# A change to a kernel

A Trainium2 kernel in raw Bass. Each change is traced through the code before it is run; then its result is given, and at the end why.

## The inputs

From the reference program:

~~~python
D_MODEL = 1024
BATCH = 1
SEQ = 512
DEPTH = 1
CTX_LEN = 256
GRID_W = 64
HEAD_DIM = 128
N_Q_HEADS = D_MODEL // HEAD_DIM
N_KV_HEADS = N_Q_HEADS // 4
GQA_GROUP = N_Q_HEADS // N_KV_HEADS
ROPE_AXIS_DIM = HEAD_DIM // 2
ROPE_THETA = 10000.0
Q_BLOCK = 128
CONV_DIM = D_MODEL
CONV_WIDTH = 31
PEER_HEADS = 8
PEER_N_KEYS = 128
PEER_EXPERTS = PEER_N_KEYS * PEER_N_KEYS
PEER_TOPK = 16
PEER_KEY_DIM = 256
PEER_HALF = PEER_KEY_DIM // 2
PEER_CHUNK = 128
N_MOD = 6
EPS = 1e-6
Q_W = N_Q_HEADS * HEAD_DIM
KV_W = N_KV_HEADS * HEAD_DIM
IN_SPLITS = (Q_W, Q_W + KV_W, Q_W + 2 * KV_W, Q_W + 2 * KV_W + 2 * CONV_DIM, Q_W + 2 * KV_W + 2 * CONV_DIM + D_MODEL)
IN_W = IN_SPLITS[-1] + D_MODEL
DEPTH_2 = 2
CHUNK = 64
CONV_CH = 512
CONV_WIDTH_2 = 3
GLA_HEADS = 4
GLA_DK = 64
GLA_DV = 128
GLA_KW = GLA_HEADS * GLA_DK
GLA_VW = GLA_HEADS * GLA_DV
GATE_RANK = 16
GATE_NORMALIZER = 16.0
GATE_LOG_MIN = -1.0
MIX_WIDTH = CONV_CH + GLA_VW
D_FF = 2816
N_EXPERTS = 8
TOP_K = 2
def setup_inputs(seed=0):
    out = dict(first_inputs(seed))
    for name, value in second_inputs(seed + 1).items():
        if name != "x":
            out[name + "_2"] = value
    return out
def setup_inputs(seed=0):
    import zlib
    import numpy as np
    out = dict(_drawn_inputs(seed))
    spreads = {}
    factors = {'ctx': 3.351,
     'b_mod': 2.731,
     'q_norm_g': 8.0,
     'k_norm_g': 8.0,
     'conv_b': 7.305,
     'conv_ln_b': 8.0,
     'gk_b_2': 8.0,
     'gla_norm_w_2': 8.0}
    for name, (base, spread) in spreads.items():
        noise = np.random.default_rng([zlib.crc32(name.encode()), seed]).standard_normal(out[name].shape)
        drawn = base * np.exp(spread * noise) if base else spread * noise
        out[name] = __import__('jax').numpy.asarray(drawn.astype(out[name].dtype))
    for name, factor in factors.items():
        out[name] = (out[name] * factor).astype(out[name].dtype)
    return out
~~~

## The kernel

This version passes the check below. Parts that the changes do not touch are left out, as marked.

~~~python
from contextlib import ExitStack, contextmanager
import numpy as np
import concourse.bass as bass
from concourse import mybir
F32 = mybir.dt.float32
U32 = mybir.dt.uint32
I32 = mybir.dt.int32
F32R = mybir.dt.float32r
ACT = mybir.ActivationFunctionType
ALU = mybir.AluOpType
AX = mybir.AxisListType
ds = bass.ds
P = 128
D = 1024
KT = D // P
T = 512
TT = T // P
# ... lines 18 to 28 left out
GH, GDK, GDV, GCH = 4, 64, 128, 64
NCH = T // GCH
CONV2 = 4
TAPS2 = 3
FF = 2816
FT = FF // P
NE = 8
EPS, LN_EPS = 1e-6, 1e-5
ALPHA = 4.0 ** 0.25
SLOTS = 4
# ... lines 39 to 47 left out
ROWS = 20
# ... lines 49 to 61 left out
VECTORS = {}
def _vector_columns():
    at = 0
# ... lines 65 to 70 left out
        VECTORS[name] = (at, width)
# ... lines 72 to 76 left out
    at = 0
# ... lines 78 to 85 left out
        self.sem, self.base = sem, 0
    def at(self, n):
        return self.base + n
    def close(self, n):
        self.base += n
# ... lines 91 to 97 left out
class Program:
# ... lines 99 to 103 left out
        self.used = 0
    def sb(self, name, shape, dt=F32, scope=None):
        return (scope or self.ctx).enter_context(self.nc.sbuf_tensor(name, shape, dt))
    def ps(self, name, shape, dt=F32):
        return self.ctx.enter_context(self.nc.psum_tensor(name, shape, dt))
    def sig(self, name):
        if name not in self.signals:
            self.signals[name] = Signal(self.ctx.enter_context(self.nc.semaphore(name)))
        return self.signals[name]
    def vec(self, name, i=0, n=1):
        at, _ = VECTORS[name]
        return self.vectors[:, ds(at + i, n)]
    def const(self, name, rows=P, a=0, b=None):
        at, w = CONSTS[name]
        return self.consts[0:rows, at + a:at + (w if b is None else b)]
# ... lines 119 to 148 left out
    def slabs(self, pe, first, n, product, every=1):
# ... lines 150 to 184 left out
    def round_slab(self, act, s, base, i):
        rounded = self.sig("slab_rounded")
        act.wait_ge(self.landed[(base + i) % SLOTS], 16 * ((base + i) // SLOTS + 1))
        if i >= 2:
            act.wait_ge(self.slab_used, base + i - 1)
        act.activation(s.high[:, i % 2, :], self.ring[(base + i) % SLOTS][:, 0:D], ACT.Copy).then_inc(rounded.sem, 1)
    def split_slabs(self, pool, s, base, n):
        rounded, split = self.sig("slab_rounded"), self.sig("slab_split")
        for i in range(n):
            pool.wait_ge(rounded.sem, rounded.at(i + 1))
            pool.tensor_tensor(s.low[:, i % 2, :], self.ring[(base + i) % SLOTS][:, 0:D], s.high[:, i % 2, :].bitcast(F32),
                               ALU.subtract).then_inc(split.sem, 1)
    def round_source(self, act, s, src):
        rounded = self.sig("h_rounded")
        for k in range(KT):
            act.activation(s.hhigh[:, k, :], src[:, k, :], ACT.Copy).then_inc(rounded.sem, 1)
    def split_source(self, dve, s, src):
        rounded, split = self.sig("h_rounded"), self.sig("h_split")
        for k in range(KT):
            dve.wait_ge(rounded.sem, rounded.at(k + 1))
            dve.tensor_tensor(s.hlow[:, k, :], src[:, k, :], s.hhigh[:, k, :].bitcast(F32), ALU.subtract).then_inc(split.sem, 1)
    def fine(self, pe, s, offset=0, source=None, ready=0):
        split, h_split = self.sig("slab_split"), self.sig("h_split")
        hhigh, hlow = (s.hhigh, s.hlow) if source is None else source
# ... lines 209 to 219 left out
    def close_split(self, slabs, sources=1):
# ... lines 221 to 228 left out
    def normalise(self, src, width, eps, outs, centre=False, also=None, averages=True):
        nc, squares = self.nc, self.squares
        squared, summed, rooted, inverted = (self.sig(n) for n in ("squared", "summed", "rooted", "inverted"))
        centred, averaged, scaled, normed = (self.sig(n) for n in ("centred", "averaged", "scaled", "normed"))
        total = self.side[:, 0, 0:width]
        mean = self.side[:, 1, 0:width]
        root, inv = self.stat[:, 0, 0:width], self.stat[:, 1, 0:width]
        ones = self.const("ones")
# ... lines 237 to 274 left out
            def _(pe):
                if centre and averages:
                    for k in range(KT):
                        mm = pe.matmul(mean, ones, src[:, k, 0:width], start=k == 0, stop=k == KT - 1)
                    mm.then_inc(averaged.sem, 1)
                if also is not None:
                    also[1](pe)
                for k in range(KT):
                    pe.wait_ge(squared.sem, squared.at(k + 1))
                    mm = pe.matmul(total, ones, squares[:, k, 0:width], start=k == 0, stop=k == KT - 1)
                mm.then_inc(summed.sem, 1)
# ... lines 286 to 294 left out
    def norm_act(self, act, s, eps, scale, bias):
        squared, summed, rooted, centred = (self.sig(n) for n in ("squared", "summed", "rooted", "centred"))
        scaled, normed, rounded = (self.sig(n) for n in ("scaled", "normed", "h_rounded"))
# ... lines 298 to 300 left out
        act.wait_ge(summed.sem, summed.at(1))
        act.activation(self.stat[:, 0, :], self.side[:, 0, :], ACT.Sqrt, bias=self.eps[eps], scale=1.0 / D).then_inc(rooted.sem, 1)
        for k in range(KT):
            act.wait_ge(scaled.sem, scaled.at(k + 1))
            act.activation(self.h[:, k, :], self.x[:, k, :], ACT.Identity, scale=scale(k), bias=bias(k)).then_inc(normed.sem, 1)
            act.activation(s.hhigh[:, k, :], self.x[:, k, :], ACT.Identity, scale=scale(k), bias=bias(k)).then_inc(rounded.sem, 1)
    def norm_dve(self, dve, s, gain, bias, scale, shift):
        centred, rooted, inverted, scaled = (self.sig(n) for n in ("centred", "rooted", "inverted", "scaled"))
        normed, rounded, split, folded = (self.sig(n) for n in ("normed", "h_rounded", "h_split", "folded"))
        dve.tensor_tensor(s.fold[:, 0, :], gain, scale, ALU.mult).then_inc(folded.sem, 1)
        dve.tensor_tensor(s.fold[:, 1, :], bias, scale, ALU.mult).then_inc(folded.sem, 1)
# ... lines 312 to 315 left out
        dve.wait_ge(rooted.sem, rooted.at(1))
        dve.reciprocal(self.stat[:, 1, :], self.stat[:, 0, :]).then_inc(inverted.sem, 1)
        dve.wait_ge(inverted.sem, inverted.at(1))
        dve.wait_ge(folded.sem, folded.at(3))
        for k in range(KT + 1):
            if k < KT:
                dve.tensor_tensor(self.x[:, k, :], self.x[:, k, :], self.stat[:, 1, :], ALU.mult).then_inc(scaled.sem, 1)
            if k:
                dve.wait_ge(normed.sem, normed.at(k))
                dve.wait_ge(rounded.sem, rounded.at(k))
                dve.tensor_tensor(s.hlow[:, k - 1, :], self.h[:, k - 1, :], s.hhigh[:, k - 1, :].bitcast(F32), ALU.subtract).then_inc(split.sem, 1)
    def spin(self, pe, n):
        for _ in range(n):
            pe.matmul(self.side[:, 3, 0:2 * P], self.const("ones"), self.consts[:, 0:2 * P], start=True, stop=True)
    def norm_pe(self, pe):
        squared, summed = self.sig("squared"), self.sig("summed")
        self.spin(pe, 4)
        for k in range(KT):
            pe.wait_ge(squared.sem, squared.at(k + 1))
# ... lines 335 to 352 stand in the diff
            pe.wait_ge(self.taken, self.used + j - SLOTS + 1)
            product(j, j).then_inc(self.slab_used, 1)
    def close_norm(self):
        for name, n in (("centred", KT), ("squared", KT), ("summed", 1), ("rooted", 1), ("inverted", 1), ("scaled", KT), ("normed", KT), ("folded", 3)):
            self.sig(name).close(n)
    def fetch_row(self, eng, s, rows, columns, n):
        j = n % ROW_SLOTS
        landed, dotted = self.sig(f"row_slab_landed{j}"), self.sig("row_dotted")
        if n >= ROW_SLOTS:
            eng.wait_ge(dotted.sem, dotted.at(n - ROW_SLOTS + 1))
# ... lines 363 to 366 left out
        at = s.mring[n % ROW_SLOTS]
        dve.tensor_tensor_reduce(at, at, cond, 1.0, 0.0, ALU.mult, ALU.add, out).then_inc(dotted.sem, 1)
    def add_bias(self, dve, out, bias, n):
        dotted, biased = self.sig("row_dotted"), self.sig("mod_biased")
        dve.wait_ge(dotted.sem, dotted.at(n))
        dve.tensor_tensor(out, out, bias, ALU.add).then_inc(biased.sem, 1)
# ... lines 373 to 378 left out
    def second_gains(self, dve, layer):
        at = layer * NMOD
        self.add_bias(dve, self.mod2[:, at:at + NMOD], self.vec("ada_b", at, NMOD), NMOD)
        for n, part in enumerate((1, 2, 4, 5)):
            dve.tensor_scalar(self.cooked[:, 3 + 4 * layer + n, :], self.mod2[:, at + part * KT:at + (part + 1) * KT],
                              1.0, None, ALU.add).then_inc(self.sig("cooked").sem, 1)
    def gain_of(self, dve, row, at, name):
        cooked = self.sig("cooked")
        dve.scalar_tensor_tensor(self.cooked[:, row, :], at, 1.0, self.vec(name, 0, KT), ALU.add, ALU.mult).then_inc(cooked.sem, 1)
    def begin(self, s):
        nc, d, sig = self.nc, self.d, self.sig
        ready, loaded, arrived = sig("cond_ready"), sig("loaded"), sig("x_loaded")
        squared, summed, rooted, inverted = sig("squared"), sig("summed"), sig("rooted"), sig("inverted")
        scaled, normed, cooked, biased = sig("scaled"), sig("normed"), sig("cooked"), sig("mod_biased")
# ... lines 393 to 399 left out
        with nc.Block() as block:
            @block.sync
            def _(sp):
                self.issue(sp, MODS + SLOTS)
            @block.scalar
            def _(act):
                act.dma_start(self.vectors[:], d["vectors"]).then_inc(sig("vectors_loaded").sem, 16)
# ... lines 407 to 422 left out
                for n, (src, squares, width) in enumerate(sources):
                    for k in range(KT):
                        act.wait_ge(scaled.sem, scaled.at(KT * n + k + 1))
                        act.activation(outs[n][:, k, 0:width], squares[:, k, 0:width], ACT.Identity, scale=self.cooked[:, n, k:k + 1],
                                       bias=self.mod[:, k, n:n + 1]).then_inc(normed.sem, 1)
                act.wait_ge(sig("small_loaded").sem, sig("small_loaded").at(16))
            @block.tensor
            def _(pe):
# ... lines 431 to 436 left out
                def square_sum(n):
                    src, squares, width = sources[n]
# ... lines 439 to 450 left out
            def _(dve):
                def inverse(n):
                    src, squares, width = sources[n]
                    dve.wait_ge(rooted.sem, rooted.at(n + 1))
                    dve.reciprocal(inverses[n], roots[n]).then_inc(inverted.sem, 1)
                def products(n):
                    src, squares, width = sources[n]
# ... lines 458 to 483 left out
        side_ready, side_taken = self.sig("side_ready"), self.sig("side_taken")
        base, KV = self.used, 4
        fine, N = base + KV, 40
        added, averaged = self.sig("x_summed"), self.sig("averaged")
        with nc.Block() as block:
            @block.sync
            def _(sp):
                self.issue(sp, base + KV + N + SLOTS)
# ... lines 492 to 506 left out
                pe.matmul(self.side[:, 2, :], self.const("ones"), s.sum[:], start=True, stop=True).then_inc(averaged.sem, 1)
# ... lines 508 to 590 left out
        base = self.used
# ... lines 592 to 594 left out
        centred, squared, rooted, inverted, scaled, normed = (self.sig(n) for n in ("centred", "squared", "rooted", "inverted", "scaled", "normed"))
        root, inv, mean = self.stat[:, 0, :], self.stat[:, 1, :], self.side[:, 2, :]
        with self.nc.Block() as block:
            @block.sync
            def _(sp):
                for row, who in enumerate((0, 2)):
                    sp.dma_start(self.crow[:, row, :], self.d["cond"][:, who, :]).then_inc(second.sem, 16)
                self.issue(sp, base + KT + SLOTS)
# ... lines 603 to 621 left out
                act.wait_ge(self.sig("summed").sem, self.sig("summed").at(1))
# ... lines 623 to 649 left out
        for signal in (centred, squared, scaled, normed):
# ... lines 651 to 658 left out
    def attend(self, s):
        sig = self.sig
        squared, summed, rooted, inverted = sig("h_squared"), sig("h_summed"), sig("h_rooted"), sig("h_inverted")
        tabled, turned, products, rotated = sig("q_staged"), sig("h_turned"), sig("h_products"), sig("h_rotated")
        lined, spread, normed, ranked = sig("diagonal"), sig("side_ready"), sig("h_normed"), sig("cond_ready")
        scored, topped, biased = sig("scored"), sig("topped"), sig("biased")
        powered, inverse, probable = sig("powered"), sig("inverse"), sig("probable")
        flipped, moved_a, moved_b = sig("flipped"), sig("moved_a"), sig("moved_b")
        weighted, kept = sig("weighted"), sig("kept")
        scale = float(P) ** -0.5
        TILES = HEADS * TT
        KEYS = KV_HEADS * TT + KV_HEADS * CTX // P
        flat = lambda tile: tile.rearrange("p a n -> p (a n)")
        sums = self.side[:, 0, 0:KEYS + TILES]
# ... lines 673 to 685 left out
            def _(sp):
                sp.dma_start(self.x[:], self.d["x"]).then_inc(sig("x_again").sem, 16)
                sp.wait_ge(sig("x_again").sem, sig("x_again").at(16))
# ... lines 689 to 710 left out
                        mm = pe.transpose(flips(st // 4)[:, st % 4, :], s.p[:, n % 2, st * P:(st + 1) * P], self.const("ident"))
# ... lines 712 to 757 left out
                    act.activation(s.diag[:, c, :], self.const("ident"), ACT.Copy, scale=s.inv[:, c:c + 1]).then_inc(lined.sem, 1)
# ... lines 759 to 853 left out
        for signal in (scored, topped, biased, powered, inverse, probable, flipped, moved_a, moved_b):
# ... lines 855 to 870 left out
        base = self.used
        merged, squared, summed = self.sig("merged"), self.sig("squared"), self.sig("summed")
# ... lines 873 to 876 left out
            def _(sp):
                self.issue(sp, base + 2 * KT + SLOTS)
# ... lines 879 to 930 left out
    def flip_tiles(self, src, dst, to_natural, after=None, ahead=False):
        flipped, copied = self.sig("tiles_flipped"), self.sig("tiles_copied")
# ... lines 933 to 939 left out
                def _(sp):
                    self.issue(sp, self.used + SLOTS)
# ... lines 942 to 951 left out
                        mm = pe.transpose(at, tile, self.const("ident"))
# ... lines 953 to 970 left out
        chain, soft = self.sig("pick_chain"), self.sig("soft_chain")
# ... lines 972 to 1036 left out
        sig, d = self.sig, self.d
        row_used, coefficient = sig("row_used"), sig("coefficient")
        pe_used, lined, gelued = sig("pe_row_used"), sig("diagonal"), sig("gelued")
        soft, powered, weighted = sig("soft_chain"), sig("w_powered"), sig("h_inverted")
        keyed, scored, staged = sig("keys_loaded"), sig("key_scored"), sig("key_staged")
        rooted, inverted, scaled, normed = sig("rooted"), sig("inverted"), sig("scaled"), sig("normed")
        flipped, y_copied, y_flipped, y_added = sig("tiles_flipped"), sig("row_added"), sig("x_flipped"), sig("merged")
        y_squared, y_summed, y_rooted, y_scaled = sig("h_squared"), sig("h_summed"), sig("h_rooted"), sig("h_normed")
        summed, chain, post = sig("summed"), sig("pick_chain"), sig("residual_chain")
        landed = [sig(f"row_landed{j}") for j in range(ROWS)]
        base, n = self.used, 2 * PH
# ... lines 1048 to 1051 left out
        sums, y_turned, total = flat(self.side[:, 0:2, :]), self.side[:, 2:4, :], self.side[:, 2, 0:P]
# ... lines 1053 to 1068 left out
            def _(sp):
                sp.dma_start(s.keys, d["keys"]).then_inc(keyed.sem, 16)
                self.issue(sp, base + n + SLOTS)
# ... lines 1072 to 1172 left out
                def line(g, j):
                    number = PTOP * g + j
                    if number >= DIAGS:
                        act.wait_ge(pe_used.sem, pe_used.at(number - DIAGS + 1))
                    act.activation(s.diag[:, number % DIAGS, :], self.const("ident"), ACT.Copy, scale=s.coef[:, g % 2, j:j + 1]).then_inc(lined.sem, 1)
# ... lines 1178 to 1302 left out
        for j, signal in enumerate(landed):
            signal.close(16 * len([row for row in consumer if row % ROWS == j]))
        for signal in (row_used, pe_used, lined):
            signal.close(PTOP * HEADS_ALL)
        for signal in (coefficient, gelued, soft, powered, weighted):
# ... lines 1308 to 1317 left out
        for signal in (flipped, y_copied, y_flipped, y_squared, y_summed, y_rooted, y_scaled):
# ... lines 1319 to 1322 left out
    def mix_in(self, s, layer, gain=None, bias=None, gains=None, biases=None, scale=None, shift=None):
        base = self.used
        sig = self.sig
        chain, low, gate, split = sig("mix_chain"), sig("low"), sig("decay"), sig("slab_split")
        N, QK, V = 24, 16, 20
        with self.nc.Block() as block:
            @block.sync
            def _(sp):
                self.issue(sp, base + N + SLOTS)
# ... lines 1332 to 1361 left out
            def _(pool):
                self.split_slabs(pool, s, base, N)
# ... lines 1364 to 1408 left out
            def _(dve):
# ... lines 1410 to 1431 left out
                dve.wait_ge(gate.sem, gate.at(2))
                dve.scalar_tensor_tensor(s.b[:], s.z[:], -1.0, s.z[:], ALU.mult, ALU.max).then_inc(gate.sem, 1)
                dve.wait_ge(gate.sem, gate.at(5))
# ... lines 1435 to 1439 left out
                dve.tensor_tensor(s.z[:].rearrange("p a (n c) -> p (a n) c", c=GCH),
                                          chunks[:, :, GCH - 1:GCH].to_broadcast([P, 2 * NCH, GCH]), chunks, ALU.subtract).then_inc(gate.sem, 1)
                dve.wait_ge(self.taken, base + 16)
                dve.wait_ge(gate.sem, gate.at(9))
                step(dve.scalar_tensor_tensor(s.qk[:, 0:2, :], s.qk[:, 0:2, :], float(GDK) ** -0.5, s.eb[:], ALU.mult, ALU.mult))
                step(dve.tensor_tensor(s.enb[:], s.enb[:], s.qk[:, 2:4, :], ALU.mult))
                step(dve.tensor_tensor(s.kout[:], s.z[:], s.qk[:, 2:4, :], ALU.mult))
                s.steps = n[0]
        chain.close(s.steps)
        low.close(3)
        gate.close(9)
        self.close_split(N)
# ... lines 1452 to 1469 stand in the diff
                    mm.then_inc(flipped.sem, 1)
                for h in range(GH):
                    pe.wait_ge(masked.sem, masked.at(h + 1))
                    for t in range(TT):
                        at = slice(t * P, (t + 1) * P)
# ... lines 1475 to 1512 stand in the diff
                    dve.wait_ge(flipped.sem, flipped.at(p + 1))
                    for r in range(2):
                        dve.tensor_scalar(s.kon[:, r, p, :], self.side[:, p, :], half[:, r:r + 1], None, ALU.mult).then_inc(parted.sem, 1)
# ... lines 1516 to 1601 stand in the diff
    def dense_up(self, s, gain, bias, gains, biases, scale, shift):
        base = self.used
        made, halved, done = self.sig("hidden_made"), self.sig("hidden_rounded"), self.sig("hidden_split")
        N = 2 * FT
        with self.nc.Block() as block:
            @block.sync
            def _(sp):
                self.issue(sp, base + N + SLOTS)
            @block.tensor
            def _(pe):
                self.norm_pe(pe)
                self.fine_pair(pe, s)
                self.fine_rest(pe, s)
                self.slabs(pe, SLOTS, N - SLOTS, self.fine(pe, s, SLOTS, ready=None))
            @block.gpsimd
            def _(pool):
                self.split_slabs(pool, s, base, N)
            @block.scalar
            def _(act):
                def high(f):
                    act.wait_ge(made.sem, made.at(f + 1))
                    act.activation(s.hidden[0][:, f, :], s.ab[2 * (f % 2)], ACT.Copy).then_inc(halved.sem, 1)
# ... lines 1624 to 1626 left out
                for i in range(N):
                    f, part = divmod(i, 2)
                    act.wait_ge(self.slab_used, base + i + 1)
# ... lines 1630 to 1633 left out
                    act.activation(s.ab[2 * (f % 2) + part], self.bank[:, i % SLOTS, :], ACT.Copy if part else ACT.Silu).then_inc(self.taken, 1)
# ... lines 1635 to 1640 left out
            def _(dve):
                def low(f):
                    dve.wait_ge(halved.sem, halved.at(f + 1))
                    dve.tensor_tensor(s.hidden[1][f], s.ab[2 * (f % 2)], s.hidden[0][:, f, :].bitcast(F32), ALU.subtract).then_inc(done.sem, 1)
                self.norm_dve(dve, s, gains, biases, scale, shift)
                for f in range(FT):
                    dve.wait_ge(self.taken, base + 2 * f + 2)
                    dve.tensor_tensor(s.ab[2 * (f % 2)], s.ab[2 * (f % 2)], s.ab[2 * (f % 2) + 1], ALU.mult).then_inc(made.sem, 1)
                    low(f)
        for signal in (made, halved, done):
# ... lines 1651 to 1654 left out
    def dense_down(self, s, gain):
        base, N, WIDTH = self.used, 2 * KT, HALF_FT * P
        columns = list(range(NMOD, 2 * NMOD))
        each = NMOD // KT
        chain, rounded, split = self.sig("residual_chain"), self.sig("slab_rounded"), self.sig("slab_split")
        second, ready = self.sig("second_cond"), self.sig("cond_ready")
        x_summed, averaged = self.sig("x_summed"), self.sig("averaged")
        with self.nc.Block() as block:
            @block.sync
            def _(sp):
                sp.dma_start(self.crow[:, 1, :], self.d["cond"][:, 2, :]).then_inc(second.sem, 16)
                self.issue(sp, base + N + SLOTS)
# ... lines 1667 to 1680 left out
                pe.matmul(self.side[:, 1, :], self.const("ones"), s.sum[:], start=True, stop=True).then_inc(averaged.sem, 1)
            @block.gpsimd
            def _(pool):
                for i in range(N):
                    pool.wait_ge(rounded.sem, rounded.at(i + 1))
                    pool.tensor_tensor(s.low[:, i % 2, :], self.ring[(base + i) % SLOTS][:, 0:WIDTH], s.high[:, i % 2, :].bitcast(F32),
                                       ALU.subtract).then_inc(split.sem, 1)
            @block.scalar
            def _(act):
                def round_slab(i):
                    act.wait_ge(self.landed[(base + i) % SLOTS], 16 * ((base + i) // SLOTS + 1))
                    if i >= 2:
                        act.wait_ge(self.slab_used, base + i - 1)
                    act.activation(s.high[:, i % 2, :], self.ring[(base + i) % SLOTS][:, 0:WIDTH], ACT.Copy).then_inc(rounded.sem, 1)
# ... lines 1695 to 1736 left out
        sig, d = self.sig, self.d
        centred, squared, summed, rooted = sig("centred"), sig("squared"), sig("summed"), sig("rooted")
        inverted, scaled, normed = sig("inverted"), sig("scaled"), sig("normed")
        flipped, copied, stored = sig("tiles_flipped"), sig("tiles_copied"), sig("tokens_stored")
        routed, member, ranked, chain = sig("routed"), sig("member"), sig("ranked"), sig("route_chain")
        weights, numbered, marked, placed = sig("route_exp"), sig("numbered"), sig("places_marked"), sig("slots_placed")
        at = 2 * KT * 16
        FLIPS = TT * KT // 4
        total, mean = self.side[:, 0, :], self.side[:, 1, :]
        root, inv = self.stat[:, 0, :], self.stat[:, 1, :]
# ... lines 1747 to 1749 left out
            def _(sp):
                for t in range(TT):
                    sp.wait_ge(copied.sem, copied.at(TT + t + 1))
                    sp.dma_start(s.tokens[t * P:(t + 1) * P, :], s.hn[:, t, :]).then_inc(stored.sem, 16)
                sp.wait_ge(stored.sem, stored.at(16 * TT))
# ... lines 1755 to 1909 left out
            def _(pool):
                pool.iota(s.token[:], pattern=[[0, TOP2], [P, TT]], base=0, channel_multiplier=1).then_inc(numbered.sem, 1)
# ... lines 1912 to 1930 left out
        sig, d = self.sig, self.d
        used, gathered, numbered = sig("moe_used"), sig("slots_gathered"), sig("slots_numbered")
        flipped, x_rounded, ready = sig("x_flipped"), sig("x_rounded"), sig("x_ready")
# ... lines 1934 to 1962 left out
            def _(sp):
                def slabs(of, column):
                    e = sp.value_load(s.owner[0:1, ds(column, 1)], min_val=0, max_val=NE - 1)
                    for i in range(MOE_SLABS):
                        sp.wait_ge(split.sem, split.at(MOE_SLABS * of["step"] + i + 1))
                        if i == s.kept_over:
                            sp.wait_ge(x_kept.sem, x_kept.at(16 * TT))
                        sp.dma_start(s.wring[i % MOE_SLOTS], weights[ds(e * MOE_SLABS + i, 1)].rearrange("a p n -> (a p) n")
                                     ).then_inc(landed[i % MOE_SLOTS].sem, 16)
                with sp.Fori(0, DOUBLES) as i:
                    slabs(single(i), i + DOUBLES)
                    slabs(double(i), i)
                for j in range(TAILS):
                    slabs(tail(j), 2 * DOUBLES + j)
# ... lines 1977 to 2074 left out
                def round_slab(step, i):
                    act.wait_ge(landed[i % MOE_SLOTS].sem, landed[i % MOE_SLOTS].at(16 * (PER * step + i // MOE_SLOTS + 1)))
                    act.wait_ge(used.sem, used.at(MOE_SLABS * step + i + 1))
                    act.activation(s.high[:, i % ROUNDED, :], s.wring[i % MOE_SLOTS], ACT.Copy).then_inc(rounded.sem, 1)
# ... lines 2079 to 2207 left out
            def _(sp):
                sp.dma_start(s.xn, s.kept_x.rearrange("(t p) n -> p t n", p=P)).then_inc(back.sem, 16)
                sp.dma_start(s.last, self.d["last"]).then_inc(loaded.sem, 16)
                for t in range(TT):
                    sp.wait_ge(scaled.sem, scaled.at(t + 1))
                    sp.dma_start(self.d["out"][t * P:(t + 1) * P, :], s.y[:, t, :]).then_inc(done.sem, 16)
                sp.wait_ge(done.sem, done.at(16 * TT))
            @block.gpsimd
            def _(pool):
                for t in range(TT):
                    for c in range(TOP2):
                        j = c * TT + t
                        pool.indirect_dma_start(out=s.rows[:, j, :], out_offset=None, in_=s.slots_y,
                                                in_offset=bass.IndirectOffsetOnAxis(ap=s.slot[:, j:j + 1], axis=0)).then_inc(rows[j].sem, 16)
            @block.tensor
            def _(pe):
                for k in range(KT):
                    pe.wait_ge(lined.sem, lined.at(k + 1))
                    mm = pe.matmul(gain[:, k * P:(k + 1) * P], self.const("ones"), s.diag[:, k, :], start=True, stop=True)
                mm.then_inc(spread.sem, 1)
# ... lines 2228 to 2284 left out
    def build(self):
        nc, d = self.nc, self.d
        with self.ctx:
# ... lines 2288 to 2313 left out
                def _(dve):
                    dve.memset(eps[:, 0:1], EPS)
                    dve.memset(eps[:, 1:2], LN_EPS)
                    dve.memset(eps[:, 2:3], 1.0)
# ... lines 2318 to 2419 left out
            for layer in range(2):
                with ExitStack() as scope:
# ... lines 2422 to 2431 left out
                    with ExitStack() as inner:
# ... lines 2433 to 2437 left out
                        s.hhigh = self.over(f"mix_hhigh{layer}", self.squares, [P, KT, T])
                        s.hlow = self.sb(f"mix_hlow{layer}", [P, KT, T], F32R, scope=inner)
                        s.high = self.sb(f"mix_high{layer}", [P, 2, D], F32R, scope=inner)
                        s.low = self.sb(f"mix_low{layer}", [P, 2, D], F32R, scope=inner)
                        if layer:
                            s.fold = self.sb("mix_fold", [P, 2, KT], scope=inner)
                            self.mix_in(s, layer, vec("ln2_g"), vec("ln2_b"), self.vec("ln2_g", 0, KT), self.vec("ln2_b", 0, KT),
                                        self.cooked[:, 7, :], self.mod2[:, NMOD:NMOD + KT])
                        else:
                            self.mix_in(s, layer)
                    with ExitStack() as inner:
# ... lines 2449 to 2466 stand in the diff
                        class s:
                            pass
                        s.hidden = (self.sb("hidden_high", [P, FT, T], F32R, scope=scope),)
                        hidden_low = self.sb("hidden_low", [P, FT, T], F32R, scope=scope)
                        s.hidden += ([hidden_low[:, f, :] for f in range(FT)],)
                        with ExitStack() as inner:
                            own = self.sb("ffn_ab", [P, 2, T], scope=inner)
                            s.ab = [self.stat[:, 0, :], self.stat[:, 1, :], own[:, 0, :], own[:, 1, :]]
                            s.high = self.sb("ffn_high", [P, 2, D], F32R, scope=inner)
                            s.low = self.sb("ffn_low", [P, 2, D], F32R, scope=inner)
                            s.hhigh = self.over("ffn_hhigh", self.squares, [P, KT, T])
# ... lines 2478 to 2568 left out
            def _(sp):
                sp.dma_start(out, ap).then_inc(sem, 16)
                sp.wait_ge(sem, 16)
# ... lines 2572 to 2577 left out
def _mixer(w):
    slabs = _slabs(w[:, 0:24 * P], W_IN2_ORDER)
# ... lines 2580 to 2673 left out
~~~

## The check

Each version is built for the chip and then run in the instruction-level simulator with its race detector on. The run must end, and the outputs must be finite and agree with the reference within bounds. A version can fail by a data race, a semaphore race, a deadlock, NaN or inf, wrong values, a read of memory that it has not written, or a refusal by the build. The simulator fills memory that was never written with NaN and refuses most reads of bytes that still belong to an earlier tile.

## Change 1, to the kernel above

~~~diff
--- before.py
+++ after.py
@@ -335,18 +335,21 @@
             mm = pe.matmul(self.side[:, 0, :], self.const("ones"), self.squares[:, k, :], start=k == 0, stop=k == KT - 1)
         mm.then_inc(summed.sem, 1)
         self.spin(pe, 16)
+    def fine_chunk(self, pe, s, k):
+        h_split = self.sig("h_split")
+        pe.wait_ge(h_split.sem, h_split.at(k + 1))
+        at = slice(k * P, (k + 1) * P)
+        for slot in range(2):
+            for n, (w, x) in enumerate(((s.high, s.hhigh), (s.low, s.hhigh), (s.high, s.hlow))):
+                mm = pe.matmul(self.bank[:, slot, :], w[:, slot, at], x[:, k, :], start=k == 0 and n == 0, stop=k == KT - 1 and n == 2)
+            if k == KT - 1:
+                mm.then_inc(self.slab_used, 1)
     def fine_pair(self, pe, s):
-        split, h_split = self.sig("slab_split"), self.sig("h_split")
+        split = self.sig("slab_split")
         pe.wait_ge(self.taken, self.used - SLOTS + 2)
         pe.wait_ge(split.sem, split.at(2))
         for k in range(KT):
-            pe.wait_ge(h_split.sem, h_split.at(k + 1))
-            at = slice(k * P, (k + 1) * P)
-            for slot in range(2):
-                for n, (w, x) in enumerate(((s.high, s.hhigh), (s.low, s.hhigh), (s.high, s.hlow))):
-                    mm = pe.matmul(self.bank[:, slot, :], w[:, slot, at], x[:, k, :], start=k == 0 and n == 0, stop=k == KT - 1 and n == 2)
-                if k == KT - 1:
-                    mm.then_inc(self.slab_used, 1)
+            self.fine_chunk(pe, s, k)
     def fine_rest(self, pe, s):
         product = self.fine(pe, s, ready=None)
         for j in range(2, SLOTS):
@@ -1452,18 +1455,32 @@
         if layer:
             self.close_norm()
         self.used += N
-    def linear_attention(self, s, layer):
+    def attend_linearly(self, s, layer, gain):
+        base = self.used
         sig = self.sig
-        masked, scored, weighed = sig("k_masked"), sig("gla_scored"), sig("gla_weighed")
-        flipped, parted, added, chain = sig("kout_flipped"), sig("kout_parted"), sig("kv_made"), sig("state_chain")
+        flipped, masked, scored, weighed, parted = sig("kout_flipped"), sig("k_masked"), sig("gla_scored"), sig("gla_weighed"), sig("kout_parted")
+        added, chain = sig("kv_made"), sig("state_chain")
         made, squared, summed, rooted = sig("o_made"), sig("o_squared"), sig("o_summed"), sig("o_rooted")
-        oc = sig("o_chain")
+        oc, lined, spread = sig("o_chain"), sig("diagonal"), sig("side_ready")
+        rounded, split, slab_split = sig("h_rounded"), sig("h_split"), sig("slab_split")
+        moved, x_summed, averaged = sig("residual_chain"), sig("x_summed"), sig("averaged")
         half = self.const("half")
         qin = s.qk[:, 0:2, :]
         PAIRS = GH // 2
+        EACH = NCH // 2 + NCH - 2
+        sums = self.bank[:, 2, 0:GH * TT]
+        inverse = lambda h: self.bank[:, 3 - h % 2, :]
         with self.nc.Block() as block:
+            @block.sync
+            def _(sp):
+                self.issue(sp, base + KT + SLOTS)
             @block.tensor
             def _(pe):
+                def spread_inverse(h):
+                    pe.wait_ge(lined.sem, lined.at(h + 1))
+                    if h >= 2:
+                        pe.wait_ge(oc.sem, oc.at(GH + h))
+                    pe.matmul(inverse(h), self.const("ones"), s.diag[:, h, :], start=True, stop=True).then_inc(spread.sem, 1)
                 for p in range(PAIRS):
                     for t in range(TT):
                         mm = pe.transpose(self.side[:, p, t * P:(t + 1) * P], s.kout[:, p, t * P:(t + 1) * P], self.const("ident"))
@@ -1475,38 +1492,86 @@
                         mm = pe.matmul(self.bank[:, h, at], s.kmask[:, h, at], qin[:, h // 2, at], start=True, stop=True)
                     mm.then_inc(scored.sem, 1)
                 for p in range(PAIRS):
-                    after = weighed if p == 0 else parted
-                    pe.wait_ge(after.sem, after.at(GH))
                     if p == 0:
-                        pe.wait_ge(parted.sem, parted.at(2))
+                        pe.wait_ge(parted.sem, parted.at(GH))
+                    else:
+                        pe.wait_ge(weighed.sem, weighed.at(GH))
                     for n in range(NCH):
-                        place = (self.bank if p == 0 else self.side)[:, n // 2, (n % 2) * 2 * P:(n % 2 + 1) * 2 * P]
+                        place = (self.side if p == 0 else self.bank)[:, n // 2, (n % 2) * 2 * P:(n % 2 + 1) * 2 * P]
                         mm = pe.matmul(place, s.kon[:, n % 2, p, (n // 2) * P:(n // 2 + 1) * P],
                                        s.v[:, n // 2, 2 * p:2 * p + 2, :].rearrange("p a n -> p (a n)"), start=True, stop=True)
                         if n % 2:
                             mm.then_inc(added.sem, 1)
                 for h in range(GH):
                     p = h // 2
-                    pe.wait_ge(chain.sem, chain.at((p + 1) * (NCH // 2 + NCH - 2)))
-                    if p == 0 and h == 0:
-                        pass
+                    pe.wait_ge(chain.sem, chain.at((p + 1) * EACH))
                     for t in range(TT):
-                        pe.matmul(self.bank[:, h, t * P:(t + 1) * P], s.v[:, t, h, :], s.a[:, h, t * P:(t + 1) * P],
+                        pe.matmul(self.side[:, h, t * P:(t + 1) * P], s.v[:, t, h, :], s.a[:, h, t * P:(t + 1) * P],
                                   start=True, stop=False, skip_group_check=True)
                         for r in range(2):
                             n = 2 * t + r
                             if n:
-                                mm = pe.matmul(self.bank[:, h, n * GCH:(n + 1) * GCH],
+                                mm = pe.matmul(self.side[:, h, n * GCH:(n + 1) * GCH],
                                                s.state[:, p, n - 1, (h % 2) * P:(h % 2 + 1) * P],
                                                qin[:, p, n * GCH:(n + 1) * GCH], start=False, stop=r == 1, skip_group_check=True)
                     mm.then_inc(made.sem, 1)
                 for h in range(GH):
                     pe.wait_ge(squared.sem, squared.at(h + 1))
-                    if h == 0:
-                        pe.wait_ge(chain.sem, chain.at(PAIRS * (NCH // 2 + NCH - 2)))
-                    pe.matmul(self.side[:, h, :], self.const("ones"), s.sq[:, h, :], start=True, stop=True).then_inc(summed.sem, 1)
+                    for t in range(TT):
+                        mm = pe.matmul(sums[:, h * TT + t:h * TT + t + 1], s.sq[:, h, t * P:(t + 1) * P], self.const("ones", b=1), start=True, stop=True)
+                mm.then_inc(summed.sem, 1)
+                pe.wait_ge(slab_split.sem, slab_split.at(2))
+                for k in range(CONV2):
+                    self.fine_chunk(pe, s, k)
+                spread_inverse(0)
+                spread_inverse(1)
+                for h in range(GH):
+                    self.fine_chunk(pe, s, CONV2 + h)
+                    if h + 2 < GH:
+                        spread_inverse(h + 2)
+                self.fine_rest(pe, s)
+                self.slabs(pe, SLOTS, KT - SLOTS, self.fine(pe, s, SLOTS, ready=None))
+                self.spin(pe, 4)
+                pe.wait_ge(x_summed.sem, x_summed.at(KT - 1))
+                pe.matmul(self.side[:, 1, :], self.const("ones"), s.sum[:], start=True, stop=True).then_inc(averaged.sem, 1)
+            @block.gpsimd
+            def _(pool):
+                self.split_slabs(pool, s, base, KT)
+            @block.scalar
+            def _(act):
+                def line(h):
+                    for t in range(TT):
+                        n = h * TT + t
+                        mm = act.activation(s.diag[:, h, t * P:(t + 1) * P], self.const("ident"), ACT.Copy, scale=s.inv[:, n:n + 1])
+                    mm.then_inc(lined.sem, 1)
+                def round_chunk(k):
+                    act.activation(s.hhigh[:, k, :], s.y[:, k, :], ACT.Copy).then_inc(rounded.sem, 1)
+                def round_head(h):
+                    act.wait_ge(oc.sem, oc.at(GH + 2 + h))
+                    round_chunk(CONV2 + h)
+                for i in range(2):
+                    self.round_slab(act, s, base, i)
+                for k in range(CONV2):
+                    round_chunk(k)
+                for h in range(GH):
+                    act.wait_ge(made.sem, made.at(h + 1))
+                    act.activation(s.sq[:, h, :], self.side[:, h, :], ACT.Square).then_inc(squared.sem, 1)
+                act.wait_ge(summed.sem, summed.at(1))
+                act.activation(s.root[:], sums, ACT.Sqrt, bias=self.eps[EPS], scale=1.0 / GDV).then_inc(rooted.sem, 1)
+                act.wait_ge(oc.sem, oc.at(GH + 1))
+                line(0)
+                line(1)
+                for h in range(GH):
+                    round_head(h)
+                    if h + 2 < GH:
+                        line(h + 2)
+                for i in range(2, KT):
+                    self.round_slab(act, s, base, i)
             @block.vector
             def _(dve):
+                def low(k):
+                    dve.wait_ge(rounded.sem, rounded.at(k + 1))
+                    dve.tensor_tensor(s.hlow[:, k, :], s.y[:, k, :], s.hhigh[:, k, :].bitcast(F32), ALU.subtract).then_inc(split.sem, 1)
                 for h in range(GH):
                     dve.tensor_scalar(s.kmask[:, h, :], s.enb[:, h // 2, :], half[:, h % 2:h % 2 + 1], None, ALU.mult).then_inc(masked.sem, 1)
                 for p in range(PAIRS):
@@ -1516,86 +1581,59 @@
                 for h in range(GH):
                     dve.wait_ge(scored.sem, scored.at(h + 1))
                     dve.tensor_tensor(s.a[:, h, :].rearrange("p (t n) -> p t n", n=P),
-                                                 self.bank[:, h, :].rearrange("p (t n) -> p t n", n=P),
-                                                 self.const("causal").unsqueeze(1).to_broadcast([P, TT, P]), ALU.mult).then_inc(weighed.sem, 1)
+                                      self.bank[:, h, :].rearrange("p (t n) -> p t n", n=P),
+                                      self.const("causal").unsqueeze(1).to_broadcast([P, TT, P]), ALU.mult).then_inc(weighed.sem, 1)
                 k = 0
                 for p in range(PAIRS):
-                    source = self.bank if p == 0 else self.side
+                    source = self.side if p == 0 else self.bank
                     for n in range(NCH // 2):
                         dve.wait_ge(added.sem, added.at(p * (NCH // 2) + n + 1))
                         dve.tensor_tensor(s.state[:, p, 2 * n:2 * n + 2, :], source[:, n, :].rearrange("p (a m) -> p a m", a=2),
-                                                   self.const("pair").unsqueeze(1).to_broadcast([P, 2, 2 * P]), ALU.mult).then_inc(chain.sem, 1)
+                                          self.const("pair").unsqueeze(1).to_broadcast([P, 2, 2 * P]), ALU.mult).then_inc(chain.sem, 1)
                         k += 1
                     for n in range(1, NCH - 1):
                         dve.wait_ge(chain.sem, chain.at(k))
                         dve.scalar_tensor_tensor(s.state[:, p, n, :], s.state[:, p, n - 1, :],
-                                                          s.eb[:, p, (n + 1) * GCH - 1:(n + 1) * GCH], s.state[:, p, n, :],
-                                                          ALU.mult, ALU.add).then_inc(chain.sem, 1)
+                                                 s.eb[:, p, (n + 1) * GCH - 1:(n + 1) * GCH], s.state[:, p, n, :],
+                                                 ALU.mult, ALU.add).then_inc(chain.sem, 1)
                         k += 1
-                assert k == PAIRS * (NCH // 2 + NCH - 2)
+                assert k == PAIRS * EACH
+                for n in range(CONV2):
+                    low(n)
                 for h in range(GH):
-                    dve.wait_ge(rooted.sem, rooted.at(h + 1))
-                    dve.reciprocal(s.inv[:], s.root[:, h, :]).then_inc(oc.sem, 1)
-                    dve.wait_ge(oc.sem, oc.at(3 * h + 1))
-                    dve.tensor_tensor(s.inv[:], self.bank[:, h, :], s.inv[:], ALU.mult).then_inc(oc.sem, 1)
-                    dve.wait_ge(oc.sem, oc.at(3 * h + 2))
-                    dve.scalar_tensor_tensor(s.y[:, CONV2 + h, :], s.inv[:],
-                                                   self.vectors[:, VECTORS["gla_g"][0] + layer:VECTORS["gla_g"][0] + layer + 1],
-                                                   s.gate[:, h, :], ALU.mult, ALU.mult).then_inc(oc.sem, 1)
-                    dve.wait_ge(oc.sem, oc.at(3 * h + 3))
-            @block.scalar
-            def _(act):
-                for h in range(GH):
-                    act.wait_ge(made.sem, made.at(h + 1))
-                    act.activation(s.sq[:, h, :], self.bank[:, h, :], ACT.Square).then_inc(squared.sem, 1)
-                for h in range(GH):
-                    act.wait_ge(summed.sem, summed.at(h + 1))
-                    act.activation(s.root[:, h, :], self.side[:, h, :], ACT.Sqrt, bias=self.eps[EPS], scale=1.0 / GDV).then_inc(rooted.sem, 1)
-        for signal in (masked, scored, weighed, parted, made, squared, summed, rooted):
-            signal.close(GH)
-        flipped.close(2)
-        added.close(NCH)
-        chain.close(PAIRS * (NCH // 2 + NCH - 2))
-        oc.close(3 * GH)
-    def residual(self, s, src, gain):
-        base = self.used
-        chain, x_summed, averaged = self.sig("residual_chain"), self.sig("x_summed"), self.sig("averaged")
-        with self.nc.Block() as block:
-            @block.sync
-            def _(sp):
-                self.issue(sp, base + KT + SLOTS)
-            @block.tensor
-            def _(pe):
-                self.slabs(pe, 0, SLOTS, self.fine(pe, s))
-                self.slabs(pe, SLOTS, KT - SLOTS, self.fine(pe, s, SLOTS, ready=None))
-                self.spin(pe, 4)
-                pe.wait_ge(x_summed.sem, x_summed.at(KT - 1))
-                pe.matmul(self.side[:, 1, :], self.const("ones"), s.sum[:], start=True, stop=True).then_inc(averaged.sem, 1)
-            @block.gpsimd
-            def _(pool):
-                self.split_slabs(pool, s, base, KT)
-            @block.scalar
-            def _(act):
-                for i in range(2):
-                    self.round_slab(act, s, base, i)
-                self.round_source(act, s, src)
-                for i in range(2, KT):
-                    self.round_slab(act, s, base, i)
-            @block.vector
-            def _(dve):
-                self.split_source(dve, s, src)
+                    dve.wait_ge(squared.sem, squared.at(h + 1))
+                    dve.scalar_tensor_tensor(s.y[:, CONV2 + h, :], self.side[:, h, :],
+                                             self.vectors[:, VECTORS["gla_g"][0] + layer:VECTORS["gla_g"][0] + layer + 1],
+                                             s.gate[:, h, :], ALU.mult, ALU.mult).then_inc(oc.sem, 1)
+                dve.wait_ge(rooted.sem, rooted.at(1))
+                dve.reciprocal(s.inv[:], s.root[:]).then_inc(oc.sem, 1)
+                for h in range(GH + 1):
+                    if h < GH:
+                        dve.wait_ge(spread.sem, spread.at(h + 1))
+                        dve.wait_ge(oc.sem, oc.at(h + 1))
+                        dve.tensor_tensor(s.y[:, CONV2 + h, :], inverse(h), s.y[:, CONV2 + h, :], ALU.mult).then_inc(oc.sem, 1)
+                    if h:
+                        low(CONV2 + h - 1)
                 for i in range(KT):
                     dve.wait_ge(self.slab_used, base + i + 1)
                     dve.tensor_scalar(self.stat[:, i % 2, :], self.bank[:, i % SLOTS, :], gain(i), None, ALU.mult).then_inc(self.taken, 1)
                     dve.wait_ge(self.taken, base + i + 1)
-                    dve.scalar_tensor_tensor(self.x[:, i, :], self.x[:, i, :], ALPHA, self.stat[:, i % 2, :], ALU.mult, ALU.add).then_inc(chain.sem, 1)
-                    dve.wait_ge(chain.sem, chain.at(i + 1))
+                    dve.scalar_tensor_tensor(self.x[:, i, :], self.x[:, i, :], ALPHA, self.stat[:, i % 2, :], ALU.mult, ALU.add).then_inc(moved.sem, 1)
+                    dve.wait_ge(moved.sem, moved.at(i + 1))
                     if i:
                         if i > 1:
                             dve.wait_ge(x_summed.sem, x_summed.at(i - 1))
                         dve.tensor_tensor(s.sum[:], s.sum[:] if i > 1 else self.x[:, 0, :], self.x[:, i, :], ALU.add).then_inc(x_summed.sem, 1)
+        for signal in (masked, scored, weighed, parted, made, squared, lined, spread):
+            signal.close(GH)
+        summed.close(1)
+        rooted.close(1)
+        flipped.close(2)
+        added.close(NCH)
+        chain.close(PAIRS * EACH)
+        oc.close(2 * GH + 1)
         self.close_split(KT)
-        chain.close(KT)
+        moved.close(KT)
         x_summed.close(KT - 1)
         averaged.close(1)
         self.used += KT
@@ -2449,18 +2487,17 @@
                         s.kmask = s.cch[:, 0:4, :]
                         s.sq = s.cch[:, 4:8, :]
                         s.a = self.sb(f"a{layer}", [P, GH, T], scope=inner)
-                        s.kon = self.squares[:, 0:4, :].rearrange("p (r a) n -> p r a n", r=2)
+                        s.diag = s.a
+                        s.kon = self.squares[:, 4:8, :].rearrange("p (r a) n -> p r a n", r=2)
                         s.state = self.sb(f"state{layer}", [P, 2, NCH, 2 * GDV], scope=inner)
-                        s.root = s.kmask
-                        s.inv = self.stat[:, 0, :]
-                        self.linear_attention(s, layer)
-                    with ExitStack() as inner:
+                        s.root = self.sb(f"gla_root{layer}", [P, GH * TT], scope=inner)
+                        s.inv = self.sb(f"gla_inv{layer}", [P, GH * TT], scope=inner)
                         s.hhigh = self.over(f"res_hhigh{layer}", self.squares, [P, KT, T])
                         s.hlow = self.over(f"res_hlow{layer}", self.h, [P, KT, T])
                         s.high = self.sb(f"res_high{layer}", [P, 2, D], F32R, scope=inner)
                         s.low = self.sb(f"res_low{layer}", [P, 2, D], F32R, scope=inner)
                         s.sum = self.sb(f"res_sum{layer}", [P, T], scope=inner)
-                        self.residual(s, s.y, lambda i: self.cooked[:, 4 + 4 * layer, ds(i, 1)])
+                        self.attend_linearly(s, layer, lambda i: self.cooked[:, 4 + 4 * layer, ds(i, 1)])
                 gain = lambda i: self.cooked[:, 6 + 4 * layer, ds(i, 1)]
                 if layer == 0:
                     with ExitStack() as scope:
~~~

### Trace

1. The diff, in order.
- `fine_chunk` is cut out of `fine_pair`: banks 0 and 1, `h_split`, `slab_used`. `fine_pair` keeps its waits on `taken` and `slab_split`.
- `linear_attention` and `residual` merge into `attend_linearly`, one block. PE: pair 0 of the state products moves to `side`, pair 1 to `bank`, and outputs go to `side[:, h]`. Sums of squares become 16 single columns of bank 2, and inverses are spread through banks 3 and 2.
- ACT: slab rounding and chunks 0..3 come first, then squares, one Sqrt, diagonals, head rounding.
- DVE: `low(0..3)` after the state, unscaled y, reciprocal, scaled y, `low(4..7)`, then the old residual loop.
- Closes: `summed` and `rooted` 1, `oc` 2*GH+1, `lined` and `spread` GH.
- Allocation: `kon` to `squares[:, 4:8]`, `diag = s.a`, own `root` and `inv`; `high`, `low`, `sum` now live beside `a` and `state`.

2. Does `fine_chunk` keep `fine_pair`'s order? For each k it waits `h_split.at(k + 1)`, issues 3 products per slot, starts at k=0 and n=0, stops at k=7 and n=2, and increments `slab_used` for slots 0 and 1. `fine_pair` is unchanged in effect.

3. The merged block calls `fine_chunk` without `pe.wait_ge(self.taken, ...)`. Who last read banks 0 and 1? First DVE reads scores (`weighed`, 4), then the pair 1 state sources. PE waits `weighed.at(4)` before overwriting them, and `chain.at(20)` before output heads 2 and 3. EACH = 4+6 = 10, so 20 covers all pair 1 bank reads. `slab_split.at(2)` is waited explicitly. Banks 0 and 1 are free.

4. Side banks. Transposes write `side[:, 0]` and `side[:, 1]`; DVE reads them into `kon` and raises `parted` to 4. PE waits `parted.at(4)` before putting pair 0 products on `side[:, 0..3]`. Head 0 output overwrites `side[:, 0]` after `chain.at(10)`, when all pair 0 sources have been read. Head 2 waits for 20. While heads 0 and 1 go to side, DVE may read pair 1 from bank, which is a different PSUM tensor.

5. Accumulation in `side[:, h]`: t=0 starts columns 0:128, n=1 adds to 64:128. t=1 starts 128:256; by the Trainium skill's PSUM page this clears bits of the whole bank, not data. Columns 0:128 are already complete, and each later add lands in columns just started. The last, n=7, adds to 448:512. Values hold.

6. Sums. For h=0,t=0 the output is bank 2 column 0; for h=3,t=3 column 15. Stationary is `sq[:, h, 128 columns]`, moving is `const("ones", b=1)`, which gives `at:at+1`, one column. Result: token on the partition, sum over 128 dv. Each is one closed product, so repeated clearing is harmless. `summed` rises once, on the last; the TensorE page says matmuls complete in program order. ACT waits 1.

7. Sqrt reads [128,16] from PSUM into `root`; DVE waits `rooted.at(1)` and writes `inv`, `oc` = 5 after four unscaled heads. ACT waits `oc.at(GH + 1)` = 5 before `line(0)`. Diagonal (h,t) is ident times `inv[:, 4h+t]`; ones.T @ diag gives inv[token] on every partition, as the old `side` sums did. Scale 1/GDV and eps are kept.

8. `s.diag = s.a`: is `a` still being read? `oc` = 5 follows `squared.at(4)`, which follows `made` 4, hence every product reading `a`. Closed. Only the fourth activation of a line increments `lined`; the ScalarE queue is stated strict FIFO, but in-order completion is inferred. Back-to-back activates overlap slightly. This is a small residual doubt for the first three pieces, though the last write is also the last of the same pipeline.

9. Inverse banks. h=0 bank 3, h=1 bank 2 (the sums): PE waits `lined.at(2)`, after the Sqrt via `rooted` and `oc`. h=2 returns to bank 3 and waits `oc.at(6)`: 4 unscaled, 1 reciprocal, head 0 scaled. h=3 waits 7, head 1 read from bank 2. Exact.

10. Deadlock around the interleaving? ACT: line 0, line 1, round_head 0 (oc 6), line 2, round_head 1 (oc 7), line 3, heads 2 and 3 (8, 9). DVE: head 0 needs spread 1; head 1 needs spread 2, then low(4) needs rounded 5. PE: chunk 4 needs split 5, then spread 3. DVE head 2 needs spread 3, then low(5); PE chunk 5 needs 6, then spread 4; DVE head 3, low(6); last trip low(7); PE chunk 7 needs 8. Each wait is met by an earlier item. `low(0..3)` need rounded 4, which ACT gives before any `made` wait.

11. Bank 2 and 3 reuse by `fine_rest`: `split.at(8)` follows rounded 8, which follows `oc` 9, the last read of an inverse. Its `taken` thresholds are base-1 and base, already met. Slab 2 rounding waits `slab_used` base+1, so `high[:, 0]` is free; slab 3 waits base+2. The `slabs` call is the one `dense_up` also makes after `fine_rest`.

12. `hhigh` over `squares`: chunks 0..3 are written while `kon` is live, but `kon` now occupies 4:8. ACT writes chunk 4 after oc 6, which DVE reaches after `added` 8, so all `kon` reads are finished. `spin` writes `side[:, 3]` after all reads of it (ordered through split 8). `inv` no longer lies in `stat`, so the final loop is free to write it.

13. `hlow` over `self.h`, and y written from `squared.at(1)` on while PE still reads `v`, `qk`, `state` for later heads. Do `v`, `qk`, `gate` or `y` alias one another or `h`? Their allocation lines are left out; `h` is not shown holding any of them. It stays open, with nothing printed against it.

14. y ordering: scaled head h waits `oc.at(h + 1)`; ACT rounds after `oc.at(6 + h)`; low waits rounded. DVE operands: one PSUM input each for the unscaled and scaled products, SBUF output. Legal.

15. Space: a 8 KiB, state 16, high 8, low 8, sum 2, root and inv 128 bytes, about 42 KiB together. The printed part of `mix_in`'s inner scope is hlow 16, high 8, low 8 = 32 KiB and, with `layer` 1, 64 bytes of `fold`, plus left-out lines. The dense phase holds 88+4+16 = 108 KiB. The total cannot be formed, which leaves a moderate risk.

16. Closes: made, squared, lined, spread 4; oc 4+1+4 = 9 = 2*GH+1; added 8; chain 20; h_rounded and h_split 8 each through `close_split(KT)` as in the removed `residual`. All match.

17. No fault appears in the printed lines. The riskiest new access is the early `hhigh` write over `squares` beside `kon`, closed by `s.kon = self.squares[:, 4:8, :]` and `act.wait_ge(oc.sem, oc.at(GH + 2 + h))`. What remains is unseen aliasing with `self.h` and the space total. The forecast is a pass.

Verdict before the run: it passes the check (chance of passing: 80 in 100).

### Result

The version passed the check. It also gave the right result on a Trainium2 chip.

## Why change 1 passed

A near version failed with a data race:

~~~text
PsumBankConflict: PSUM bank conflict (core 0): DVE READ(psum) and the earlier Activation READ(psum) both use PSUM bank 4, partitions 0-31, and nothing orders them: the earlier instruction is Activation instruction #1114 and engine DVE is only synchronized with Activation instructions through #1113.
Prior Instruction I-15307 : ACT Activation wait:S[o_made]>=1 out=[dt.float32@h_set+2048:[[4096, 128], [1, 512]]] in=[dt.float32@psum_set+2048:[[4096, 128], [1, 512]], 0, 1, 0] func=ActivationFunctionType.Square  update:S[o_squared]++1
[cut]
~~~

From that version to this one:

~~~diff
--- before.py
+++ after.py
@@ -1459,6 +1459,6 @@
         base = self.used
         sig = self.sig
-        flipped, masked, scored, weighed, parted = sig("k_flipped"), sig("masked"), sig("scored"), sig("weighed"), sig("parted")
-        added, chain = sig("state_added"), sig("state_chain")
+        flipped, masked, scored, weighed, parted = sig("kout_flipped"), sig("k_masked"), sig("gla_scored"), sig("gla_weighed"), sig("kout_parted")
+        added, chain = sig("kv_made"), sig("state_chain")
         made, squared, summed, rooted = sig("o_made"), sig("o_squared"), sig("o_summed"), sig("o_rooted")
         oc, lined, spread = sig("o_chain"), sig("diagonal"), sig("side_ready")
@@ -1602,5 +1602,5 @@
                     low(n)
                 for h in range(GH):
-                    dve.wait_ge(made.sem, made.at(h + 1))
+                    dve.wait_ge(squared.sem, squared.at(h + 1))
                     dve.scalar_tensor_tensor(s.y[:, CONV2 + h, :], self.side[:, h, :],
                                              self.vectors[:, VECTORS["gla_g"][0] + layer:VECTORS["gla_g"][0] + layer + 1],
~~~

`self.side[:, h, :]`, which holds head h's output, now has two readers on different engines. ACT squares it after `made.at(h + 1)`, and DVE multiplies it by the gate into `s.y`. The PSUM skill page says reads by two engines of one bank and quadrant at the same time collide.

The version is kept right by `dve.wait_ge(squared.sem, squared.at(h + 1))`. The increment sits on the Square itself, so DVE reads head h only once ACT has left that bank. Meanwhile ACT may read head h+1 in the next bank.

The near version waited for `made.at(h + 1)`, which released both readers together. Its message names I-15307, the Square waiting for `o_made` at 1. The input offset 2048 divided by 512 fp32 gives bank 4, `side[:, 0]`. The DVE instruction is cut off; likely it is head 0's `scalar_tensor_tensor`.

Before the change, DVE read `self.bank[:, h, :]` after `rooted.at(h + 1)`, which followed `summed` and `squared` for that head. That chain already put the Square first.

The trace in hindsight. The near version's danger was not examined: no step asks whether ACT and DVE read one `side` bank together. Steps 7 and 8 come nearest, with "`oc` = 5 follows `squared.at(4)`", but use it for `s.a`. Step 17 ranks the `hhigh` write beside `kon` as riskiest; its lines do keep that order. The other recounts (10 and 20 for `chain`, 6 and 7 for the inverse banks, 9 for `oc`) agree with the code. One wording is false: step 4 calls `bank` "a different PSUM tensor" from `side`, but the message places `side[:, 0]` at offset 2048 of `psum_set`, whose rows hold 4096 fp32, all eight banks. The two are different banks of one tensor, so the step's conclusion stands.

Step 13 (aliasing of `v`, `qk`, `gate`, `y`) and step 15 (space) rested on left-out lines; the pass settles both for the build and simulator, and the chip result was also right. Step 8's doubt over `lined` showed no fault in either.

To carry over. When a change makes a second engine read a PSUM bank earlier, check that it waits for the other reader's completion and not just for the matmul that filled the bank.
